# A change to a kernel

A Trainium2 kernel in raw Bass. Each change is traced through the code before it is run; then its result is given, and at the end why.

## The inputs

From the reference program:

~~~python
D_MODEL = 2048
BATCH = 1
SEQ = 128
DEPTH = 1
DEC_BATCH = 1
DEC_SEQ = 128
PAST_LEN = 128
GRID_W = 64
NORM_EPS = 1e-6
M_HEADS = 4
M_QK = 128
M_V = 256
M_CHUNK = 64
M_QK_W = M_HEADS * M_QK
M_V_W = M_HEADS * M_V
M_GATES = 4 * M_HEADS
A_HEADS = 16
A_KV = 4
A_GROUP = A_HEADS // A_KV
A_HD = 64
A_Q_W = A_HEADS * A_HD
A_KV_W = A_KV * A_HD
WINDOW = 128
ROPE_THETA = 10000.0
D_FF = 5632
N_MOD = 9
IN_SIZES = (M_QK_W, M_QK_W, M_V_W, M_V_W, M_GATES, A_Q_W, A_KV_W, A_KV_W, D_MODEL, D_MODEL)
IN_COLS = 2 * M_QK_W + 2 * M_V_W + M_GATES + A_Q_W + 2 * A_KV_W + 2 * D_MODEL
kernel_name = 'hybrid_mlstm_swa_flow_step'
~~~

The reference program's inputs, by name, type and shape:

~~~text
x_prompt: float32 [1, 128, 2048]
x_sample: float32 [1, 128, 2048]
cache_attn_k: float32 [1, 1, 128, 4, 64]
cache_attn_v: float32 [1, 1, 128, 4, 64]
state_mlstm_C: float32 [1, 1, 2, 4, 256, 128]
state_mlstm_n: float32 [1, 1, 2, 4, 128]
state_mlstm_m: float32 [1, 1, 2, 4]
c: float32 [1, 2048]
c_ctx: float32 [2048]
ada_w: float32 [1, 2048, 18432]
ada_b: float32 [1, 18432]
norm_ffn1_w: float32 [1, 2048]
ffn1_wi: float32 [1, 2048, 11264]
ffn1_wo: float32 [1, 5632, 2048]
norm_mix_w: float32 [1, 2048]
w_in: float32 [1, 2048, 8720]
mlstm_gate_b: float32 [1, 16]
mlstm_norm_w: float32 [1, 1024]
attn_q_norm_w: float32 [1, 64]
attn_k_norm_w: float32 [1, 64]
attn_sink: float32 [1, 16]
w_proj_m: float32 [1, 1024, 2048]
w_proj_a: float32 [1, 1024, 2048]
w_out: float32 [1, 2048, 2048]
norm_ffn2_w: float32 [1, 2048]
ffn2_wi: float32 [1, 2048, 11264]
ffn2_wo: float32 [1, 5632, 2048]
~~~

## The kernel

This version passes the check below. Parts that the changes do not touch are left out, as marked.

~~~python
from contextlib import ExitStack
import numpy as np
import concourse.bass as bass
from concourse import mybir
F32 = mybir.dt.float32
F32R = mybir.dt.float32r
ALU = mybir.AluOpType
ACT = mybir.ActivationFunctionType
AX = mybir.AxisListType
P = 128
D = 2048
KD = D // P
GROUPS = 2
CTX, LAT = 0, 1
TOK = GROUPS * P
# ... lines 16 to 52 left out
QT = 6
# ... lines 54 to 56 left out
Q_UNIT = (0, 6, 16, 22)
# ... lines 58 to 109 left out
def build(nc, I, O):
    ctx = ExitStack()
    with ctx:
# ... lines 113 to 127 left out
        xT_hi = place("xT_hi", [P, KD, TOK], F32R)
        xT_lo = place("xT_lo", [P, KD, TOK], F32R)
# ... lines 130 to 146 left out
        AFTER_ACC = top[0]
# ... lines 148 to 151 left out
        hT_hi = place("hT_hi", [P, 4, TOK], F32R)
        hT_lo = place("hT_lo", [P, 4, TOK], F32R)
        xm = place("xm", [P, KD, TOK], at=AFTER_ACC)
# ... lines 155 to 171 left out
        gT = place("gT", [2 * NG, TOK], at=AFTER_ROWS)
# ... lines 173 to 221 left out
        hT2_hi = place("hT2_hi", [P, 4, TOK], F32R, at=SCR + (W_AT - SCR) % 256)
        hT2_lo = place("hT2_lo", [P, 4, TOK], F32R)
        hcT_hi = place("hcT_hi", [P, KD, TOK], F32R, at=SCR + (W_AT - SCR) % 256)
        hcT_lo = place("hcT_lo", [P, KD, TOK], F32R)
# ... lines 226 to 234 left out
        ps = nc.alloc_psum_tensor("ps", [P, 8, CH], F32)
# ... lines 236 to 246 left out
        ada_sel_done, ada_cols_done = sem("ada_sel_done"), sem("ada_cols_done")
# ... lines 248 to 255 left out
        xn_dve, xn_act = sem("xn_dve"), sem("xn_act")
# ... lines 257 to 308 left out
        def _(sp):
# ... lines 310 to 331 left out
            def ffn(f, t0):
# ... lines 333 to 341 left out
                            src[:, bass.ds(j, 1), :, n * CH:(n + 1) * CH]
                        tile(ts + n, tx, s.rearrange("p a k n -> p (a k) n"))
                if f == 0:
                    def pre_tiles(first, end):
                        for n in range(first, end):
                            q, col = PRE_TILES[n]
                            tile(t0 + n, 0, rows(wi, q)[:, :, col:col + CH])
                    sp.dma_start(x[:, CTX, :], I["x_prompt"][0]).then_inc(x_landed, 16)
                    sp.dma_start(x[:, LAT, :], I["x_sample"][0]).then_inc(x_landed, 16)
                    ada_load(0)
                    sp.wait_ge(bias_zeroed, 1)
                    bias(0)
                    ada_load(1)
                    pre_tiles(0, 3)
                    ada_load(2)
                    ada_load(3)
                    pre_tiles(3, 7)
                    ada_load(4)
                    pre_tiles(7, 8)
                    ada_load(5)
# ... lines 362 to 369 stand in the diff
                with sp.Fori(2 - f, FCH - 1) as i:
                    ffn_in(i, t0 + 8, (i - 1) * 12)
                    ffn_out(i - 1, t0 + 16, (i - 1) * 12)
                ffn_in(FCH - 1, t0 + 8 + 12 * (FCH - 2), 0)
                src = wo[0].rearrange("(q k p) n -> p q k n", k=4, p=P)
                for m, (n, b) in enumerate(PAIRS):
                    tile(t0 + 16 + 12 * (FCH - 2) + m, 0, src[:, FCH - 2 + b, :, n * CH:(n + 1) * CH])
            ffn(0, U_F1 // 2)
            w_in = I["w_in"]
            for n, c in enumerate(Z_ORDER):
                at = c * CH + (NG if c >= 6 else 0)
                for q in range(4):
                    tile(U_IN // 2 + 4 * n + q, 0, rows(w_in, q)[:, :, at:at + CH])
            with sp.Fori(0, NCH) as n:
                for q in range(4):
                    tile(U_MERGE // 2 + q, n * 12, rows(w_in, q)[:, :, bass.ds(n * CH + IN_GM, CH)])
                for q in range(4):
                    tile(U_MERGE // 2 + 4 + q, n * 12, rows(w_in, q)[:, :, bass.ds(n * CH + IN_GM + D, CH)])
                for q in range(2):
                    tile(U_MERGE // 2 + 8 + q, n * 12, rows(I["w_proj_m"], q)[:, :, bass.ds((n + n) * (CH // 2), CH)])
# ... lines 390 to 509 left out
        def _(pe):
            def ada_q(c, q):
                if q == 0:
                    at_least(pe, ada_rows_done, c)
                other = isinstance(c, int) and c in (3, 5, 7) and q < 2
                if other:
                    pe.wait_ge(ada_x_landed[q], 8 * (c - 1))
                else:
                    pe.wait_ge(ada_landed[q], landed(c, q))
                w = ada_x if other else ada_w_sb
                for j in range(4):
                    mm = pe.matmul(ps[32 * j:32 * j + 32, 6, :], ctile[:, 4 * q + j, :],
                                   w[:, q, j, :], start=(q == 0), stop=(q == 3))
                mm.then_inc(ada_used, 1)
            def ada_acc(c):
                for q in range(4):
                    ada_q(c, q)
# ... lines 527 to 534 left out
            def vec_T(c, vec, done, bank):
                pe.wait_ge(ada_cols_done, c)
# ... lines 537 to 541 left out
            def ada_sel(p, c):
                pe.wait_ge(ada_rows_done, p + 1)
                at_least(pe, ada_cols_done, c)
                for b in range(4):
                    mm = pe.matmul(ps[32 * b:32 * b + 32, 7, 0:P], cst[:, C_SEL:C_SEL + 32],
                                   ada_rows_sb[:, b * P:(b + 1) * P], start=True, stop=True)
                mm.then_inc(ada_sel_done, 1)
            def ada_T(c):
                pe.wait_ge(ada_blk_ready, c + 1)
                pe.transpose(ps[:, 7, P:2 * P], ada_rows_sb[:, 0:P], ident).then_inc(ada_T_done, 1)
            def norm(s):
                for g in range(GROUPS):
                    pe.wait_ge(diag_ready, 2 * s + g + 1)
                    for j in range(8):
                        if s == 1 and g == 0 and j == 7:
                            pe.wait_ge(acc_done, ADDED + 4)
                        if s == 2 and g == 0 and j == 3:
                            pe.wait_ge(y_read, 1)
                        if g == LAT:
                            pe.wait_ge(xm_act if j % 2 else xm_ready, 4 + 8 * (s - 1) + j // 2 + 1)
                        for b in range(2):
                            k = 2 * j + b
                            mm = pe.matmul(ps[:, j, b * TOK + g * P:b * TOK + (g + 1) * P],
                                           x[:, g, k * P:(k + 1) * P], diag[:, g, :], start=True, stop=True)
                        mm.then_inc(norm_ps, 1)
            def norm0(banks):
                pe.wait_ge(diag_ready, 2)
                for j in banks:
                    for b in range(2):
                        for g in range(GROUPS):
                            k = 2 * j + b
                            mm = pe.matmul(ps[:, j, b * TOK + g * P:b * TOK + (g + 1) * P],
                                           x[:, g, k * P:(k + 1) * P], diag[:, g, :], start=True, stop=True)
                    mm.then_inc(norm_ps, 1)
            def unit(us, ux, hi, lo, kb, banks, first, last, halves=(0, 1), groups=(CTX, LAT)):
                pe.wait_ge(lo_ready, us + ux + 1)
                slot = us % SPL
                for kk in halves:
                    for g in groups:
                        a_hi = hi[:, kb + kk, g * P:(g + 1) * P]
                        a_lo = lo[:, kb + kk, g * P:(g + 1) * P]
                        out = ps[:, banks + g, :]
                        pe.matmul(out, a_hi, w_hi[:, slot, kk, :], start=(first and kk == 0), stop=False)
                        pe.matmul(out, a_hi, w_lo[:, slot, kk, :], start=False, stop=False)
                        mm = pe.matmul(out, a_lo, w_hi[:, slot, kk, :], start=False, stop=(last and kk == 1))
                if 1 in halves and LAT in groups:
                    mm.then_inc(units_done, 1)
                return mm
            def x_chunk(us, ux, banks, between=None, stage=None):
                for k in range(8):
                    if stage is not None:
                        pe.wait_ge(xT_lo_ready, 8 * stage + k + 1)
                        if k == 0:
                            pe.wait_ge(xm_act, 8 * stage + 1)
                    unit(us + k, ux, xT_hi, xT_lo, 2 * k, banks, k == 0, k == 7)
                    if between:
# ... lines 598 to 603 left out
            def ffn(f, u0, stage):
                def ffn_in(i, us, ux, ada=False):
                    def g_between(k):
                        if ada:
                            if k == 3:
                                ada_T(i + 6)
                                ada_quarter(i, 0)
                                ada_quarter(i, 1)
                    def u_between(k):
                        if ada:
                            if k == 5:
                                ada_quarter(i, 2)
                                ada_quarter(i, 3)
                                pe.wait_ge(ada_cols_done, 2 * i + 5)
# ... lines 618 to 621 left out
                    if ada:
                        pe.wait_ge(ada_cols_done, 2 * i + 4)
# ... lines 624 to 643 left out
                def h_transposes(i):
                    pe.wait_ge(h_done, FCH * f + i + 1)
                    if isinstance(i, int) and i == FCH - 1:
                        pe.wait_ge(acc_done, (ADDED + 4) * f + ADDED)
                    elif not isinstance(i, int) or i:
                        pe.wait_ge(acc_done, (ADDED + 4) * f + 4 * i)
                    for b in range(4):
                        for g in range(GROUPS):
                            mm = pe.transpose(ps[:, 4 + b // 2, (b % 2) * TOK + g * P:(b % 2) * TOK + (g + 1) * P],
                                              h[:, g, b * P:(b + 1) * P], ident)
                    mm.then_inc(hT_ps, 1)
                def prologue():
                    def pre_unit(m, half):
                        q, col = PRE_TILES[m // 2]
                        kb = 4 * q + 2 * (m % 2)
                        pe.wait_ge(xT_lo_ready, kb // 2 + 1)
                        first, last = kb == 0 or (col, kb) == (U_1, KD // 2), kb == KD - 2 or (col, kb) == (U_1, KD // 2 - 2)
                        banks = 2 if col == U_1 and q > 1 else PRE_BANKS[col]
                        return unit(u0 + m, 0, xT_hi, xT_lo, kb, banks, first, last, (half,))
                    def whole(*ms):
                        for m in ms:
# ... lines 665 to 727 stand in the diff
                    pe.wait_ge(silu_done, 2)
                    h_transposes(0)
                    ada_q(ADA_PRE, 0)
                    ada_q(ADA_PRE, 1)
                    whole(30)
                    ada_q(ADA_PRE, 2)
                    ada_q(ADA_PRE, 3)
                    whole(31)
                    ffn_out(0, u0 + 32, 0)
                    ada_sel(ADA_PRE, ADA_PRE)
                    h_transposes(1)
                if f == 0:
                    prologue()
                else:
                    ffn_in(0, u0, 0)
                    pe.wait_ge(silu_done, FCH + 1)
                    def g_between(k):
                        if k == 1:
                            h_transposes(0)
                    x_chunk(u0 + 16, 0, 0, g_between)
# ... lines 748 to 751 left out
                def last():
# ... lines 753 to 755 left out
                    for m, (n, b) in enumerate(PAIRS[:6]):
# ... lines 757 to 764 left out
                        if f == 0 and m == 0:
                            pe.wait_ge(gate_rows_ready, i - 1)
                            ada_sel(i + 7, 2 * i + 5)
                        if f == 0 and m == 1:
                            ada_T(i + 7)
                        if f == 0 and m == 2:
                            vec_T(2 * i + 6, vec_acc, VEC_Z, 6)
                    if f == 0:
                        pe.wait_ge(ada_cols_done, VCH2)
# ... lines 774 to 787 left out
                if f == 0:
                    with pe.Fori(2, FCH - 1) as i:
                        def sums():
                            pe.wait_ge(silu_done, i + 1)
                            vec_T(2 * i + 5, vec_acc, (i - 1) * VEC, 0)
                            pe.wait_ge(gate_rows_ready, i - 1)
                            ada_sel(i + 7, 2 * i + 5)
                        step(i, mid=sums)
                else:
                    with pe.Fori(1, 5) as t:
                        def between(n):
                            if n == 0:
                                vec_T(t + 4 * G3 - 1, vec_acc, t * VEC + VEC_F2, 6)
                        step(2 * t)
                        step(2 * t + 1, between)
                    pe.wait_ge(ada_cols_done, 4 * NMOD)
                    gate_T((G3,))
                last()
            pe.wait_ge(cst_landed, 16)
            pe.wait_ge(rows_landed, 80)
            pe.transpose(ps[:, 7, 0:80], colrows[:, :], cst[0:80, C_ID:C_ID + 80]).then_inc(cols_ps, 1)
            pe.wait_ge(biasrows_landed, 16)
# ... lines 810 to 829 stand in the diff
            norm(1)
            for m in range(2):
                x_chunk(U_IN + 8 * m, 0, 2 * m, None, 1 if m == 0 else None)
            pe.wait_ge(wg_ready, 1)
            for k in range(KD):
                for half, xT in enumerate((xT_hi, xT_lo)):
                    mm = pe.matmul(ps[0:2 * NG, 4, 0:TOK], wg[:, k, :, :].rearrange("p a n -> p (a n)"), xT[:, k, :],
                                   start=(k + half == 0), stop=(k == KD - 1 and half == 1))
            mm.then_inc(gT_ps, 1)
            def gate_values():
                pe.wait_ge(gT_ready, 1)
                pe.wait_ge(consts_landed, 16)
                for g in range(GROUPS):
                    mm = pe.matmul(ps[:, 5, g * NG:(g + 1) * NG], gT[:, g * P:(g + 1) * P], cst[0:2 * NG, C_TWO:C_TWO + NG],
                                   start=True, stop=True)
                mm.then_inc(gates_ps, 1)
            def gate_sums():
                pe.wait_ge(lf_ready, 1)
                for d in range(2):
                    mm = pe.matmul(ps[:, 4, 8 * d:8 * d + 8], cst[:, C_TRI + d * P:C_TRI + (d + 1) * P], lf[:, d, :],
                                   start=True, stop=True)
                mm.then_inc(b_ps, 1)
# ... lines 852 to 866 left out
            for v in range(16):
# ... lines 868 to 872 left out
                if v == 1:
                    pe.wait_ge(ada_cols_done, VCH2)
# ... lines 875 to 1024 left out
            def mixed_T(j):
# ... lines 1026 to 1034 left out
                for b in range(2):
                    k = 2 * j + b
                    o = ZV + k * P + k // 2 if k < 8 else ZAQ + (k - 8) * P
                    for g in range(GROUPS):
                        mm = pe.transpose(ps[:, (0, 1, 2, 3, 2, 3, 0, 1)[j], b * TOK + g * P:b * TOK + (g + 1) * P],
# ... lines 1040 to 1043 left out
            pe.wait_ge(ada_cols_done, VCH)
# ... lines 1045 to 1112 left out
            for j in range(8):
# ... lines 1114 to 1120 left out
                for b in range(2):
                    for g in range(GROUPS):
                        k = 2 * j + b
                        mm = pe.transpose(ps[:, j, b * TOK + g * P:b * TOK + (g + 1) * P], mix[:, g, k * P:(k + 1) * P], ident)
# ... lines 1125 to 1147 left out
        def _(act):
            chain = Chain(act, act_chain)
            def split(us, ux):
                if isinstance(ux, int) and us + ux >= U_END:
                    return
                slot = (us // 2) % RAW
                if us % 2 == 0:
                    act.wait_ge(raw_landed[slot], 16 * (us // 2 // RAW + 1) + ux * 2)
                at_least(act, units_done, us + ux - SPL + 1)
                half = us % 2
                act.copy(w_hi[:, us % SPL, :, :], raw_w[:, slot, 2 * half:2 * half + 2, :]).then_inc(hi_ready, 1)
# ... lines 1159 to 1192 left out
            def norm0_quarter(q):
                def hi(j):
                    act.copy(xT_hi[:, 2 * j:2 * j + 2, :], xm[:, 2 * j:2 * j + 2, :]).then_inc(xT_hi_ready, 1)
                split(Q_UNIT[q], 0)
# ... lines 1197 to 1199 left out
                act.wait_ge(xn_act, q + 1)
                for b in range(2):
                    for g in range(GROUPS):
                        k = 4 * q + 2 + b
                        ins = act.activation(xm[:, k, g * P:(g + 1) * P], xm[:, k, g * P:(g + 1) * P], ACT.Identity,
# ... lines 1205 to 1208 left out
                split(Q_UNIT[q] + 1, 0)
            def norm(s, sh, u0):
                base = 4 + 8 * (s - 1)
                def modulate(j, g):
                    act.wait_ge(norm_ps, norm_done(s, g, j))
                    for b in range(2):
                        k = 2 * j + b
                        ins = act.activation(xm[:, k, g * P:(g + 1) * P], ps[:, j, b * TOK + g * P:b * TOK + (g + 1) * P],
                                             ACT.Identity, scale=acol[:, k, g:g + 1], bias=adacols[:, sh * KD + k, g:g + 1])
                    ins.then_inc(xm_act, 1)
                def hi(j, done):
                    act.wait_ge(xm_act if j % 2 else xm_ready, base + done)
                    act.copy(xT_hi[:, 2 * j:2 * j + 2, :], xm[:, 2 * j:2 * j + 2, :]).then_inc(xT_hi_ready, 1)
# ... lines 1222 to 1232 left out
                if s == 1:
                    split(u0 + 2, 0)
# ... lines 1235 to 1240 left out
                split(u0 + AHEAD, 0)
# ... lines 1242 to 1244 left out
            def ffn(f, u0):
                def hT_hi_of(i):
                    act.wait_ge(hT_ps, FCH * f + i + 1)
                    act.copy(hT_hi[:].rearrange("p (a b) t -> p a (b t)", a=2), ps[:, 4:6, :]).then_inc(hT_hi_ready, 1)
                def hT2_hi_of_last():
                    act.wait_ge(hT_ps, FCH * (f + 1))
                    act.wait_ge(mac_done, VEC_Z if f == 0 else VEC_F2 + 4 * VEC)
                    act.copy(hT2_hi[:].rearrange("p (a b) t -> p a (b t)", a=2), ps[:, 4:6, :]).then_inc(hT_hi_ready, 1)
                def ffn_in(i, us, ux, ada=False, last=False, g3=None):
                    first = isinstance(i, int) and i == 0
                    for k in range(16):
                        if not isinstance(i, int) or k or i:
                            split(us + k + AHEAD, ux)
# ... lines 1258 to 1281 left out
                def step(i, ux, g3=None):
                    ffn_in(i, u0 + 16, ux, f == 0 and (not isinstance(i, int) or i > 1), False, g3)
                    for k in range(8):
                        split(u0 + 32 + k + AHEAD, ux)
# ... lines 1286 to 1288 left out
                def prologue():
                    for q in range(4):
                        norm0_quarter(q)
                        if q == 0:
                            xn_copy(3)
                        for m in range(Q_UNIT[q] + 2, Q_UNIT[q] + QT):
                            split(u0 + m, 0)
                        if q == 1:
                            act.wait_ge(units_done, u0 + 8)
                            act.copy(u1_half[:], ps[:, 4:6, :]).then_inc(u1_half_copied, 1)
                            for m in range(12, 16):
                                split(u0 + m, 0)
                    act.wait_ge(units_done, u0 + 24)
                    act.activation(sg[:], ps[:, 0:2, :], ACT.Silu).then_inc(silu_done, 1)
                    for m in range(28, 28 + AHEAD):
                        split(u0 + m, 0)
# ... lines 1305 to 1307 left out
                    for m in range(28 + AHEAD, 40 + AHEAD):
                        split(u0 + m, 0)
# ... lines 1310 to 1329 left out
                for e in range(13):
                    split(u0 + 32 + 24 * (FCH - 2) + e + AHEAD, 0)
# ... lines 1332 to 1340 left out
                if f == 0:
                    split(U_IN, 0)
# ... lines 1343 to 1347 left out
                    root(1, CTX)
                    split(U_IN + 1, 0)
            act.dma_start(cst[:, 0:C_TRI], I["consts"][:, 0:C_TRI]).then_inc(cst_landed, 16)
            for n, name in enumerate(("c_ctx", "c", "norm_ffn1_w", "norm_mix_w", "norm_ffn2_w")):
                src = I[name].rearrange("(k p) -> k p", p=P) if len(I[name].shape) == 1 else \
                    I[name].rearrange("a (k p) -> (a k) p", p=P)
                act.dma_start(colrows[16 * n:16 * n + 16, :], src).then_inc(rows_landed, 16)
            act.dma_start(biasrows[:], I["ada_b"][0:1, VCH1 * CH:].rearrange("a (k p) -> (a k) p", p=P)).then_inc(biasrows_landed, 16)
            act.wait_ge(cols_ps, 1)
            act.wait_ge(ctile_zeroed, 1)
            act.activation(ctile[:, :, 0:GROUPS].rearrange("p k g -> p g k"),
                           ps[:, 7, 0:GROUPS * KD].rearrange("p (g k) -> p g k", g=GROUPS),
                           ACT.Silu).then_inc(cond_silu, 1)
            root_table()
            act.wait_ge(x_landed, 32)
            for n in range(NCH):
                for g in range(GROUPS):
                    sumsq(0, n, g)
            for g in range(GROUPS):
                root(0, g)
            def xn_copy(n):
                j = 2 * n + 1
                act.wait_ge(norm_ps, j + 1)
                act.copy(xm[:, 2 * j:2 * j + 2, :].rearrange("p a t -> p (a t)"), ps[:, j, :]).then_inc(xn_act, 1)
            for n in range(3):
                xn_copy(n)
            ffn(0, U_F1)
            norm(1, SH2, U_IN)
            act.wait_ge(wg_landed, 16)
            act.copy(wg[:, :, 0, :], wg_raw[:]).then_inc(wg_hi_ready, 1)
            def evict(n):
                c, banks = Z_ORDER[n], (0, 2, 0, 2, 6, 6, 6, 4, 6)[n]
                act.wait_ge(units_done, U_IN + 8 * n + 8)
                src = ps[:, banks:banks + 2, :]
                if c in (2, 3):
                    o = ZV + 2 * (c - 2) * VW
                    dst = Z[:, :, o:o + 2 * VW].rearrange("p g (h v) -> p g h v", h=2)[:, :, :, 0:MV]
                    src = src.rearrange("p g (h v) -> p g h v", h=2)
                else:
                    o = c * CH + (MH if c > 3 else 0)
                    dst = Z[:, :, o:o + CH]
                act.activation(dst, src, ACT.Sigmoid if c in (4, 5) else ACT.Copy).then_inc(z_copied, 1)
            for v in range(32):
                if v:
                    split(U_IN + v + AHEAD, 0)
                if 1 <= v <= 4:
                    ada_tile(VCH, v - 1, v - 1)
                if v == 10:
                    act.wait_ge(consts_landed, 16)
                    act.copy(ident_r[:], cst[:, C_ID:C_ID + P])
                    act.copy(mask_r[:].rearrange("p d t -> p (d t)"), cst[:, C_MASK:C_MASK + 2 * P]).then_inc(masks_ready, 1)
# ... lines 1399 to 1419 left out
            def sv_copy(p):
                if p == 0:
                    act.wait_ge(CT_ps, 4)
                for n in range(2 * p, 2 * p + 2):
                    act.wait_ge(sv_ps, n + 1)
                    act.copy(num[:, n, :], ps[:, 2 + n % 2, 0:MV + 1]).then_inc(sv_copied, 1)
# ... lines 1426 to 1437 left out
            def mixed_hi(j):
                act.wait_ge(hcT_ps, j + 1)
                act.copy(hcT_hi[:, 2 * j:2 * j + 2, :].rearrange("p a t -> p (a t)"),
                         ps[:, (0, 1, 2, 3, 2, 3, 0, 1)[j], :]).then_inc(hcT_hi_ready, 1)
            m_tiles, m_landed = [ada_m[q % 2][:] for q in range(4)], [ada_m_landed[q % 2] for q in range(4)]
            for b in range(64):
                split(U_B + b + AHEAD, 0)
                if b in (60, 62):
                    ada_vec(VCH + 1, m_tiles, m_landed, ((b - 60) // 2,), VEC_M)
                if b == 0:
                    for n in range(2):
                        act.wait_ge(qkT_ps, n + 1)
                        act.copy(qkT[:, n, :, :].rearrange("p h t -> p (h t)"), ps[:, n, :]).then_inc(qkT_copied_act, 1)
                if b == 2:
                    for n in range(2):
                        act.wait_ge(CT_ps, n + 1)
                        act.copy(CT[:, 2 * n:2 * n + 2, 0:MV], ps[:, 4 + n, :].rearrange("p (a v) -> p a v", a=2)).then_inc(CT_copied_act, 1)
# ... lines 1455 to 1458 left out
                if b == 15:
                    act.wait_ge(inter_added, 8)
                    for n in range(2):
                        act.wait_ge(state_ps, n + 1)
                        act.copy(c_new[:, 0, 4 * n:4 * n + 4, :].rearrange("p a k -> p (a k)"), ps[:, 2 + n, :]).then_inc(state_copied_act, 1)
# ... lines 1464 to 1478 left out
                if b in (30, 31, 37):
# ... lines 1480 to 1485 left out
                    act.copy(k_dup[:, n, :, :, :], src.rearrange("p (k d) -> p k d", d=HD).unsqueeze(2).to_broadcast([P, AKV, 2, HD])
                                    ).then_inc(k_dup_ready, 1)
                if b == 38:
                    for n in range(4):
                        act.wait_ge(atT_ps, n + 1)
                        act.copy(qT[:, n // 2, 4 * (n % 2):4 * (n % 2) + 4, :].rearrange("p a t -> p (a t)"),
# ... lines 1492 to 1508 left out
            def blocks_hi(hi, src_ps, done):
                for j in range(8):
                    act.wait_ge(src_ps, j + 1)
                    act.copy(hi[:, 2 * j:2 * j + 2, :].rearrange("p a t -> p (a t)"), ps[:, j, :]).then_inc(done, 1)
            def merge(n, ux):
                for k in range(24):
                    split(U_MERGE + k + AHEAD, ux)
# ... lines 1516 to 1534 left out
            for k in range(8 * NCH - 3):
                split(U_OUT + k + AHEAD, 0)
# ... lines 1537 to 1549 left out
            for n in range(AHEAD):
                split(U_F2 + n, 0)
# ... lines 1552 to 1554 left out
        def _(dve):
            chain = Chain(dve, dve_chain)
            def split(us, ux):
                if isinstance(ux, int) and us + ux >= U_END:
                    return
                slot, half = (us // 2) % RAW, us % 2
                dve.wait_ge(hi_ready, us + ux + 1)
                dve.tensor_tensor(w_lo[:, us % SPL, :, :], raw_w[:, slot, 2 * half:2 * half + 2, :],
                                  w_hi[:, us % SPL, :, :].bitcast(F32), ALU.subtract).then_inc(lo_ready, 1)
            def ada_rows(c, par, uses):
                dve.wait_ge(ada_used, 4 * c + 4)
                dve.wait_ge(bias_landed[par], uses)
                at_least(dve, ada_T_done, c)
                dve.tensor_tensor(ada_rows_sb[:], ps[:, 6, :], ada_bias[:, par, :], ALU.add).then_inc(ada_rows_done, 1)
# ... lines 1569 to 1572 left out
            def ada_blk(c):
                dve.wait_ge(ada_sel_done, c + 1)
                dve.tensor_copy(ada_rows_sb[:, 0:P], ps[:, 7, 0:P]).then_inc(ada_blk_ready, 1)
            def ada_cols(p, c=None):
                dve.wait_ge(ada_T_done, p + 1)
                at = c if c is not None else PRE_CHUNKS[p] if p < ADA_PRE else p
                dve.tensor_copy(adacols[:, bass.ds(4 * at, 4), :],
                                ps[:, 7, P:2 * P].rearrange("p (b x) -> p b x", x=32)[:, :, 0:GROUPS]).then_inc(ada_cols_done, 1)
            def sum_cols(c, n, bank, bias, done=None):
                dve.wait_ge(ada_cols_done, c if done is None else done)
# ... lines 1583 to 1586 left out
                dve.tensor_tensor(adacols[:, bass.ds(4 * c, 4), :], small[:, 48:56].rearrange("p (g b) -> p b g", g=GROUPS),
                                  bias.unsqueeze(2).to_broadcast([P, 4, GROUPS]),
                                  ALU.add).then_inc(ada_cols_done, 1)
# ... lines 1590 to 1602 left out
                    scale = ctile[:, k, g:g + 1]
                    if n < 2:
                        ins = dve.tensor_scalar(acc[:, g, :], w, scale, None, ALU.mult)
                    else:
                        dve.wait_ge(mac_done, base + n - 1)
                        ins = dve.scalar_tensor_tensor(acc[:, g, :], w, scale, acc[:, g, :], ALU.mult, ALU.add)
                    ins.then_inc(mac_done, 1)
            def scale(s, sc):
                dve.wait_ge(ada_cols_done, 4 * (sc + 1))
                dve.scalar_tensor_tensor(
                    acol[:], adacols[:, sc * KD:(sc + 1) * KD, :], 1.0,
                    normw[:, s, :].unsqueeze(2).to_broadcast([P, KD, GROUPS]), ALU.add, ALU.mult).then_inc(acol_ready, 1)
            def variance(s, g, squares):
                dve.wait_ge(sumsq_ready, 2 * NCH * s + squares)
                chain(dve.tensor_reduce(small[:, 8 + g:9 + g], small[:, 4 * g:4 * g + NCH], AX.X, ALU.add))
                dve.tensor_scalar(small[:, 10 + g:11 + g], small[:, 8 + g:9 + g], 1.0 / D, EPS, ALU.mult, ALU.add).then_inc(var_ready, 1)
            def diagonal(s, g):
                dve.wait_ge(root_ready, 2 * s + g + 1)
                chain(dve.reciprocal(small[:, 14 + g:15 + g], small[:, 12 + g:13 + g]))
                dve.tensor_scalar(diag[:, g, :], ident, small[:, 14 + g:15 + g], None, ALU.mult).then_inc(diag_ready, 1)
            def xn_copy(n):
                j = 2 * n
                dve.wait_ge(norm_ps, j + 1)
                dve.tensor_copy(xm[:, 2 * j:2 * j + 2, :].rearrange("p a t -> p (a t)"), ps[:, j, :]).then_inc(xn_dve, 1)
            def low(j, at):
                dve.wait_ge(xT_hi_ready, at)
                dve.tensor_tensor(xT_lo[:, 2 * j:2 * j + 2, :], xm[:, 2 * j:2 * j + 2, :],
                                  xT_hi[:, 2 * j:2 * j + 2, :].bitcast(F32), ALU.subtract).then_inc(xT_lo_ready, 1)
            def norm0_quarter(q):
                ks = slice(4 * q, 4 * q + 4)
                dve.wait_ge(ada_cols_done, 2 * q + 2)
                dve.scalar_tensor_tensor(
                    acol[:, ks, :], adacols[:, SC1 * KD + 4 * q:SC1 * KD + 4 * q + 4, :], 1.0,
                    normw[:, 0, ks].unsqueeze(2).to_broadcast([P, 4, GROUPS]), ALU.add, ALU.mult).then_inc(acol_ready, 1)
                dve.wait_ge(acol_ready, q + 1)
                dve.wait_ge(xn_dve, q + 1)
                for b in range(2):
                    for g in range(GROUPS):
                        k = 4 * q + b
                        ins = dve.tensor_scalar(xm[:, k, g * P:(g + 1) * P], xm[:, k, g * P:(g + 1) * P],
                                                acol[:, k, g:g + 1], adacols[:, SH1 * KD + k, g:g + 1], ALU.mult, ALU.add)
                ins.then_inc(xm_ready, 1)
                split(Q_UNIT[q], 0)
                low(2 * q, 2 * q + 1)
                if q == 0:
                    xn_copy(3)
                dve.wait_ge(xm_act, q + 1)
                low(2 * q + 1, 2 * q + 2)
                split(Q_UNIT[q] + 1, 0)
            def norm(s, sh, u0):
                def modulate(j, g):
                    dve.wait_ge(norm_ps, norm_done(s, g, j))
                    for b in range(2):
                        k = 2 * j + b
                        ins = dve.tensor_scalar(xm[:, k, g * P:(g + 1) * P], ps[:, j, b * TOK + g * P:b * TOK + (g + 1) * P],
# ... lines 1658 to 1672 left out
                split(u0 + 1, 0)
                modulate(4, LAT)
                lows(2, 3)
                split(u0 + 2, 0)
                modulate(6, LAT)
                lows(4, 5)
                split(u0 + 3, 0)
                lows(6, 7)
            def ffn(f, u0):
# ... lines 1682 to 1696 left out
                def ffn_in(i, us, ux, ada=None, g3=None):
                    first = isinstance(i, int) and i == 0
                    for k in range(16):
                        if k or not first:
                            split(us + k + AHEAD, ux)
                        if not first and k == (2 if isinstance(i, int) and i == 1 else 0):
                            hT_lo_of(i - 1)
                        if ada is not None:
                            if k == 4:
                                ada_cols(i + 6, 2 * i + 4)
# ... lines 1707 to 1715 left out
                def ffn_out(j, us, ux, ada=None, g3=None):
                    for k in range(8):
                        if ada is not None and k == 7:
                            sum_cols(2 * j + 7, j, 0, biascol1[:, bass.ds(8 * j - 8, 4)])
                        split(us + k + AHEAD, ux)
                        if ada is not None:
                            i = j + 1
                            if k == 0:
                                gates_copy((G1,), j)
                                ada_rows(i + 7, 1, 16 * i + 48)
# ... lines 1726 to 1738 left out
                        if ada is not None and k == 7:
                            ada_blk(j + 8)
                def last(ada):
# ... lines 1742 to 1759 left out
                    for e in range(13):
                        split(e0 + e + AHEAD, 0)
                        if f == 0:
                            if e == 0:
                                gates_copy((G1,), i - 1)
                                ada_rows(i + 7, 1, 16 * i + 48)
                                d_products(i, 16)
                            if e == 3:
                                ada_blk(i + 7)
                            if e == 4:
                                ada_cols(i + 7, 2 * i + 6)
# ... lines 1771 to 1778 left out
                        if e in (7, 9):
                            dve.wait_ge(acc_done, done + e // 2 - 2)
                            gated(e // 2 - 3).then_inc(x_updated, 1)
                        if e == 10:
                            chain(gated(3))
                    added(2)
                    dve.wait_ge(acc_done, done + 3)
                    gated(2).then_inc(x_updated, 1)
                    dve.wait_ge(ctx_done, 2 * f + 1)
                    chain(fourth_gated(CTX))
                    fourth_added(CTX)
                    if f == 0:
                        scale(1, SC2)
                        split(U_IN, 0)
                        variance(1, CTX, 2 * NCH - 1)
                        diagonal(1, CTX)
                    dve.wait_ge(units_done, e0 + 16)
                    fourth_gated(LAT).then_inc(acc_done, 1)
                    dve.wait_ge(acc_done, done + 4)
                    fourth_added(LAT)
# ... lines 1799 to 1811 stand in the diff
                    dve.tensor_tensor(h[:], sg[:], ps[:, 2:4, :], ALU.mult).then_inc(h_done, 1)
                    for m in range(29, 28 + AHEAD):
                        split(u0 + m, 0)
                    c = ADA_PRE
                    for m in range(28 + AHEAD, 32 + AHEAD):
                        split(u0 + m, 0)
                        if m == 33:
                            hT_lo_of(0)
                    ada_rows(c, 0, 16 * (c // 2 + 1))
                    dve.wait_ge(units_done, u0 + 32)
                    dve.wait_ge(u1_half_copied, 1)
                    dve.tensor_tensor(u1_half[:], u1_half[:], ps[:, 2:4, :], ALU.add).then_inc(u1_summed, 1)
                    dve.wait_ge(silu_done, 2)
                    dve.wait_ge(hT_ps, 1)
                    dve.wait_ge(u1_summed, 1)
                    dve.tensor_tensor(h[:], sg[:], u1_half[:], ALU.mult).then_inc(h_done, 1)
                    ffn_out(0, u0 + 32, 0)
                    ada_blk(c)
                if f == 0:
                    prologue()
# ... lines 1832 to 1850 left out
            dve.memset(ctile[:], 0.0).then_inc(ctile_zeroed, 1)
            dve.wait_ge(ctile_zeroed, 1)
            dve.memset(ctile[:, 0, 16:17], 1.0).then_inc(one_ready, 1)
            dve.memset(adacols[:, G1 * KD:(G1 + 1) * KD, :], 0.0)
            dve.memset(m0_row[:], 0.0)
            dve.memset(apad[:], 0.0)
            for t in scan:
                ins = dve.memset(t[:], NEG)
            ins.then_inc(zeroed, 1)
            dve.wait_ge(cols_ps, 1)
            dve.wait_ge(cond_silu, 1)
            dve.tensor_copy(normw[:].rearrange("p s k -> p (s k)"), ps[:, 7, 32:80]).then_inc(biascol_copied, 1)
            dve.wait_ge(cols_ps, 2)
            dve.tensor_copy(biascol1[:], ps[:, 5, 0:72]).then_inc(biascol_copied, 1)
            dve.tensor_copy(biascol[:], ps[:, 5, 72:108]).then_inc(biascol_copied, 1)
            dve.wait_ge(biascol_copied, 3)
            for g in range(GROUPS):
                variance(0, g, 2 * NCH)
            for g in range(GROUPS):
                diagonal(0, g)
            for n in range(2):
                xn_copy(n)
            ada_rows(0, 0, 16)
            xn_copy(2)
            ada_blk(0)
            ada_cols(0)
            ada_rows(1, 1, 16)
            ada_blk(1)
            ada_cols(1)
            ffn(0, U_F1)
            norm(1, SH2, U_IN)
            dve.wait_ge(xT_lo_ready, 16)
            dve.memset(Z[:, :, ZV:ZO].rearrange("p g (h v) -> p g h v", h=MH)[:, :, :, MV:VW], 1.0).then_inc(ones_ready, 1)
            dve.wait_ge(wg_hi_ready, 1)
            dve.tensor_tensor(wg[:, :, 1, :], wg_raw[:], wg[:, :, 0, :].bitcast(F32), ALU.subtract).then_inc(wg_ready, 1)
            H = P // 2
            HN = AH + AKV
            Zqk = Z[:, :, ZAQ:ZAV]
            gate = gates[:].rearrange("p g (d i h) -> p i d g h", d=2, i=2)
            i_pre, f_pre = gate[:, 0], gate[:, 1]
            def by_dgh(t):
                return t.rearrange("p d (g h) -> p d g h", g=GROUPS)
            def gate_values():
                dve.wait_ge(misc_landed, 16 * 10)
                dve.wait_ge(gates_ps, 1)
                chain(dve.tensor_tensor(gates[:], ps[:, 5, 0:GROUPS * NG].rearrange("p (g n) -> p g n", g=GROUPS),
                                        gateb[:].unsqueeze(1).to_broadcast([P, GROUPS, NG]), ALU.add))
                absf_v = absf[:].rearrange("p (d g h) -> p d g h", d=2, g=GROUPS)
                for d in range(2):
# ... lines 1900 to 1932 left out
            for v in range(32):
                if v:
                    split(U_IN + v + AHEAD, 0)
# ... lines 1936 to 1938 left out
                if v == 16:
                    dve.wait_ge(gT_ps, 1)
                    dve.tensor_copy(gT[:], ps[0:2 * NG, 4, 0:TOK]).then_inc(gT_ready, 1)
# ... lines 1942 to 2035 left out
            for b in range(64):
# ... lines 2037 to 2042 left out
                split(U_B + b + AHEAD, 0)
# ... lines 2044 to 2136 left out
            def merge(n, ux):
                for k in range(24):
                    split(U_MERGE + k + AHEAD, ux)
# ... lines 2140 to 2155 left out
            for n in range(NCH):
                for k in range(8 if n < NCH - 1 else 5):
                    split(U_OUT + 8 * n + k + AHEAD, 0)
# ... lines 2159 to 2179 left out
            split(U_F2, 0)
# ... lines 2181 to 2207 left out
~~~

## The check

Each version is built for the chip and then run in the instruction-level simulator with its race detector on. The run must end, and the outputs must be finite and agree with the reference within bounds. A version can fail by a data race, a semaphore race, a deadlock, NaN or inf, wrong values, a read of memory that it has not written, or a refusal by the build. The simulator fills memory that was never written with NaN and refuses most reads of bytes that still belong to an earlier tile.

## Change 1, to the kernel above

~~~diff
--- before.py
+++ after.py
@@ -362,8 +362,9 @@
                     pre_tiles(8, 11)
                     ada_load(6)
                     ada_load(7)
-                    pre_tiles(11, 16)
+                    pre_tiles(11, 15)
                     ada_load(ADA_PRE)
+                    pre_tiles(15, 16)
                     ffn_out(0, t0 + 16, 0)
                 else:
                     ffn_in(0, t0, 0)
@@ -665,63 +666,63 @@
                             pre_unit(m, 0)
                             mm = pre_unit(m, 1)
                         return mm
-                    def under_two(c, m):
+                    def closing(c, m):
                         pre_unit(m, 0)
                         ada_sel(c, c)
                         pre_unit(m, 1)
                         ada_T(c)
-                        whole(m + 1)
+                    def change(c):
+                        ada_sel(c, c)
+                        ada_q(c + 1, 0)
+                        ada_T(c)
                     whole(0)
                     pe.wait_ge(xn_dve, 4)
+                    ada_q(2, 0)
                     whole(1)
-                    ada_q(2, 0)
+                    ada_q(2, 1)
                     whole(2)
-                    ada_q(2, 1)
-                    whole(3)
                     ada_q(2, 2)
+                    pre_unit(3, 0)
                     ada_q(2, 3)
+                    pre_unit(3, 1)
                     pe.wait_ge(xn_act, 4)
-                    pre_unit(4, 0)
-                    ada_sel(2, 2)
-                    ada_q(3, 0)
-                    ada_T(2)
-                    pre_unit(4, 1)
-                    ada_q(3, 1)
-                    ada_q(3, 2)
-                    ada_q(3, 3)
+                    change(2)
+                    for r in range(1, 4):
+                        ada_q(3, r)
+                    closing(3, 4)
                     whole(5)
-                    ada_sel(3, 3)
-                    ada_T(3)
-                    whole(6, 7, 8, 9)
+                    whole(6, 7)
                     ada_q(4, 0)
+                    whole(8)
+                    ada_q(4, 1)
+                    whole(9)
+                    ada_q(4, 2)
                     whole(10)
-                    ada_q(4, 1)
-                    whole(11)
+                    ada_q(4, 3)
+                    pre_unit(11, 0)
+                    change(4)
+                    pre_unit(11, 1)
+                    ada_q(5, 1)
                     pe.wait_ge(u1_half_copied, 1)
                     whole(12)
-                    ada_q(4, 2)
-                    ada_q(4, 3)
-                    pre_unit(13, 0)
-                    ada_sel(4, 4)
-                    pre_unit(13, 1)
-                    ada_q(5, 0)
-                    ada_T(4)
-                    for r in range(1, 4):
-                        ada_q(5, r)
-                    under_two(5, 14)
-                    for m in range(16, 20):
-                        whole(m)
-                        ada_q(6, m - 16)
-                    pre_unit(20, 0)
-                    ada_sel(6, 6)
-                    ada_q(7, 0)
-                    ada_T(6)
+                    ada_q(5, 2)
+                    ada_q(5, 3)
+                    closing(5, 13)
+                    whole(14, 15)
+                    whole(16)
+                    ada_q(6, 0)
+                    whole(17)
+                    ada_q(6, 1)
+                    whole(18)
+                    ada_q(6, 2)
+                    pre_unit(19, 0)
+                    ada_q(6, 3)
+                    pre_unit(19, 1)
+                    change(6)
                     for r in range(1, 4):
                         ada_q(7, r)
-                    pre_unit(20, 1)
-                    ada_sel(7, 7)
+                    closing(7, 20)
                     whole(21)
-                    ada_T(7)
                     whole(22, 23, 24, 25, 26, 27)
                     pe.wait_ge(h_done, 1)
                     whole(28, 29)
@@ -810,20 +811,21 @@
             pe.transpose(ps[:, 5, 0:108], biasrows[:, :], cst[0:108, C_ID:C_ID + 108]).then_inc(cols_ps, 1)
             pe.wait_ge(cond_silu, 1)
             pe.wait_ge(one_ready, 1)
-            ada_q(0, 0)
-            ada_q(0, 1)
-            norm0(range(4))
-            ada_q(0, 2)
+            for r in range(3):
+                ada_q(0, r)
+            norm0(range(2))
             ada_q(0, 3)
-            norm0(range(4, 5))
+            norm0(range(2, 3))
             pe.wait_ge(biascol_copied, 3)
             ada_sel(0, 0)
-            norm0(range(5, 6))
+            norm0(range(3, 4))
             ada_T(0)
-            ada_acc(1)
+            for r in range(3):
+                ada_q(1, r)
+                norm0(range(4 + r, 5 + r))
+            ada_q(1, 3)
             ada_sel(1, 1)
             ada_T(1)
-            norm0(range(6, 7))
             pe.wait_ge(ada_cols_done, 2)
             norm0(range(7, 8))
             ffn(0, U_F1, 0)
@@ -1799,13 +1801,18 @@
                 def prologue():
                     for q in range(4):
                         norm0_quarter(q)
-                        for m in range(Q_UNIT[q] + 2, Q_UNIT[q] + QT if q != 1 else Q_UNIT[2]):
+                        even, odd = 2 * q + 2, 2 * q + 3
+                        for m in range(Q_UNIT[q] + 2, Q_UNIT[q] + (6, 6, 4, 6)[q]):
                             split(u0 + m, 0)
                         if q < 3:
-                            for c in range(2 * q + 2, 2 * q + 4):
-                                ada_rows(c, c % 2, 16 * (c // 2 + 1))
-                                ada_blk(c)
-                                ada_cols(c)
+                            ada_rows(even, 0, 16 * (even // 2 + 1))
+                            ada_blk(even)
+                            ada_cols(even)
+                            for m in (12, 13, 14, 15) if q == 1 else (20, 21) if q == 2 else ():
+                                split(u0 + m, 0)
+                            ada_rows(odd, 1, 16 * (odd // 2 + 1))
+                            ada_blk(odd)
+                            ada_cols(odd)
                     split(u0 + 28, 0)
                     dve.wait_ge(units_done, u0 + 26)
                     dve.wait_ge(silu_done, 1)
~~~

### Trace

1. Inventory, in diff order.
 - SP `ffn`: `pre_tiles(11, 16)` is cut into `pre_tiles(11, 15)`, `ada_load(ADA_PRE)`, `pre_tiles(15, 16)`. This touches the raw_w slots, the ada weight tile and their landed semaphores.
 - PE `prologue`: `under_two` becomes `closing` and `change`. The ada_q, ada_sel and ada_T calls for chunks 2 to 7 move among units 0 to 21. This touches banks 6 and 7 and the unit banks 0 to 5.
 - PE main: chunks 0 and 1 are reinterleaved with norm0. The norm0 order is now 0,1 / 2 / 3 / 4,5,6 / 7. This touches all eight banks, norm_ps, ada_used, ada_sel_done and ada_T_done.
 - DVE `prologue`: splits 12..15 and 20,21 move between the even and the odd chunk's rows.
 No hunk touches the DVE main stream around `ada_rows(0, 0, 16)`, nor the ACT stream.

2. SP hunk. Tiles 0..14 are issued, then `ada_load(ADA_PRE)`, then tile 15. The bodies of `tile` and `ada_load` are left out. The waits inside the load could newly hold tile 15 back, and units 30 and 31 need that tile. PE has `ada_q(ADA_PRE, 0)` and `ada_q(ADA_PRE, 1)` before `whole(30)`, so the load is wanted first anyway. The load's own waits would be for earlier chunks, whose PE uses all stand before unit 22. Nothing printed closes a cycle here.

3. PE main, the new sequence with its counts. After `cond_silu` and `one_ready`:
 - ada_q(0,0), (0,1), (0,2): ada_used = 3.
 - norm0(0,1): waits `diag_ready` 2, norm_ps = 2.
 - ada_q(0,3): ada_used = 4.
 - norm0(2): norm_ps = 3.
 - wait biascol_copied 3, then ada_sel(0,0), which waits ada_rows_done 1.
 - norm0(3): norm_ps = 4.
 - ada_T(0): `pe.wait_ge(ada_blk_ready, c + 1)`, so 1.
 - only then ada_q(1,0) and norm0(4), which would make norm_ps = 5.

4. The DVE stream against it, unchanged and printed. After two variances and two diagonals:
 - `xn_copy(0)`: j = 0, waits norm_ps 1. Met.
 - `xn_copy(1)`: j = 2, waits norm_ps 3. PE reaches 3 after ada_q(0,3), before any wait that depends on the DVE beyond biascol_copied and diag_ready. Met.
 - `ada_rows(0, 0, 16)`: ada_used 4 is met and ada_rows_done becomes 1, so ada_sel(0,0) passes.
 - `xn_copy(2)`: j = 4, `dve.wait_ge(norm_ps, j + 1)`, so norm_ps 5.
 - `ada_blk(0)`: raises ada_blk_ready to 1.

5. Can DVE's wait for norm_ps 5 be met? PE has issued four norm0 banks, and each gives one increment (`mm.then_inc(norm_ps, 1)` sits in the `j` loop, outside the `b` loop). So norm_ps is 4 while PE sits in ada_T(0). The fifth comes from `norm0(range(4 + r, 5 + r))` with r = 0, behind that wait in PE's stream. The only other printed source of norm_ps is `norm(s)`, which comes later still on PE.

6. Can PE's wait for ada_blk_ready 1 be met from elsewhere? The printed increment is in `ada_blk`, whose first call is `ada_blk(0)`, after `xn_copy(2)` in DVE program order. A wait on a queue holds what follows it: the Trainium skill describes the VectorE queue as strict FIFO, with TensorE pulling forward only weight loads and never matmuls. So PE waits for DVE's block copy, and DVE waits for PE's bank 4. That is a closed cycle which no DMA or ACT event breaks.

7. The same pair in the old order, as a check of the counts. norm0(0..3) gave 4 and `norm0(range(4, 5))` gave 5, both before ada_sel(0,0), and norm0(5) came before ada_T(0). So DVE's xn_copy(2) was satisfied and ada_blk(0) followed. The counts agree with a passing old version, and the new order leaves ada_T(0) one bank short.

8. Is a race met before the stall? Bank 7 is written by ada_sel(0,0). Its earlier readers are the ctile activation, covered by cond_silu, and the normw copy, covered by biascol_copied 3. Bank 5 held the bias transposes and is not rewritten before the stall. Banks 0 to 3 are fresh: ACT's copies of banks 1 and 3 wait for norm_ps 2 and 4, and DVE's of banks 0 and 2 for 1 and 3. Bank 6 is read by ada_rows(0) after ada_used 4 and is not rewritten before ada_q(1,0). No race stands ahead of the hang.

9. The loop for chunk 1, if it were reached. r = 0, 1, 2 gives ada_q(1,0), norm0(4), ada_q(1,1), norm0(5), ada_q(1,2), norm0(6), and then ada_q(1,3). `ada_q` accumulates into `ps[32 * j:32 * j + 32, 6, :]`, while norm0(6) writes all 512 columns of bank 6 with start=True. By the Trainium skill's PSUM page, a start matmul clears the written bits of the bank in its quadrants and overwrites. The first three quarters of chunk 1 would be lost, and ada_q(1,3) would add onto normalised x, spoiling both the chunk and DVE's xn_copy(3) of bank 6. This is a second fault, but it lies behind the stall.

10. Prologue hunks, PE against DVE. DVE does splits 0..5, then rows 2. PE needs units 0..3 before change(2), so lo_ready reaches 4 in time. closing(3,4) runs pre_unit(4,0) with split 4 done, and its ada_sel waits for ada_rows(3), after ada_cols(2). Then splits 6..11, rows 4, splits 12..15, rows 5: change(4) sits inside unit 11, and closing(5,13) needs splits 12 and 13, done before rows 5. Next come splits 16..19, rows 6, splits 20 and 21, rows 7: change(6) follows unit 19, and closing(7,20) needs split 20. This order is consistent. In change(c), ada_q(c+1,0) rewrites bank 6 after waiting for ada_rows_done c+1, by which time rows c have been read. The ring depth SPL is left out, so ACT's back pressure cannot be counted.

11. Weighing. The cycle PE ada_T(0) → ada_blk_ready 1 → DVE xn_copy(2) → norm_ps 5 → PE norm0(4) is certain on every schedule and comes near the start. The bank 6 overwrite is real but later. The forecast is that the run stops in a deadlock before any output is written.

Verdict before the run: it deadlocks (chance of passing: 2 in 100).

### Result

The version deadlocked.

~~~text
DeadlockException: Deadlock detected!
simulate(): machine quiescent with 14 timeline(s) still parked — deadlock:
  Core 0: PE waits for DVE, DVE waits for PE.
  The program has branches, so an instruction said to be still to come may never run.
  Core 0: PE is stuck at I-1099 (Matmult, kernel.py:552): ada_blk_ready (Sem138) is 0 and must be >= 1. DVE I-9443 (TensorCopy, kernel.py:1577) would add 1, but comes 1 instruction after I-9441, where DVE is stuck; 10 more instructions would add to it.
  Core 0: DVE is stuck at I-9441 (TensorCopy, kernel.py:1628): nor
~~~

## Trying a fix

Step 6 holds: PE stands at ada_T(0) with ada_blk_ready 0, needing 1; DVE at line 1628, likely xn_copy(2), its text cut. Bank 4 must precede ada_T(0). Step 9's bank 6 overwrite needs norm0(6) after ada_sel(1, 1); bank 5 may stay inside chunk 1.

~~~diff
--- before.py
+++ after.py
@@ -819,12 +819,13 @@
             pe.wait_ge(biascol_copied, 3)
             ada_sel(0, 0)
-            norm0(range(3, 4))
+            norm0(range(3, 5))
             ada_T(0)
             for r in range(3):
                 ada_q(1, r)
-                norm0(range(4 + r, 5 + r))
+            norm0(range(5, 6))
             ada_q(1, 3)
             ada_sel(1, 1)
             ada_T(1)
+            norm0(range(6, 7))
             pe.wait_ge(ada_cols_done, 2)
             norm0(range(7, 8))
~~~

norm_ps reaches 5 before PE waits in ada_T(0), so xn_copy(2) and ada_blk(0) can run. Bank 6 is rewritten only after ada_sel(1, 1) has waited for ada_rows_done 2, and norm_ps still rises in bank order. Bank 5 follows biascol_copied 3. The remaining risk is the reordered prologue, never reached so far: its printed waits close no cycle, but SPL, RAW and the body of ada_load are left out. Chance of passing: 83 in 100.

The patched version passed the check.

The pass confirms the reordered chunk 0 and 1 work together with the SP and prologue hunks, none tested alone; the patched version was not run on a chip. The patch cures both faults and gives up the interleave of banks 4 and 6 with chunk 1. "Bank 4 must precede ada_T(0)" holds only for the unchanged DVE order: moving `xn_copy(2)` behind `ada_cols(0)` would also break the cycle, with bank 6 still to mend.

## Why change 1 failed

The deciding rule comes from the code's counts together with the Trainium skill's in-order queues: VectorE is strict FIFO and TensorE's matmuls keep program order. Before the change, `norm0(range(4, 5))` stood ahead of `ada_sel(0, 0)`. A chip would therefore hang too (not run).

The second fault was never run by itself. Its rule is that no start matmul may write a bank, in the quadrants of an open accumulation, between the quarters of that accumulation; before the change `norm0(range(6, 7))` followed `ada_T(1)`.

The trace in hindsight. Steps 3 to 6 decided it, and their counts of 4 against 5 recount correctly. One detail is false, step 4: "before any wait that depends on the DVE beyond biascol_copied and diag_ready". PE also waits for `one_ready` from DVE, and `biascol_copied` is waited for only after `norm0(range(2, 3))`; both `xn_copy` waits are met all the same.

Step 9's second fault stands by the code, not run, but one detail is false: "ada_q(1,3) would add onto normalised x". Each of the four start matmuls of norm0(6) clears the bits of the whole bank in its quadrants, so only the last one's columns 384 to 511 keep theirs. `ada_q(1, 3)` would add there and overwrite columns 0 to 383; chunk 1 and bank 6 are spoiled either way. The patched version avoids this by placing norm0(6) after `ada_T(1)`.

Step 2 rested on the left-out bodies of `tile` and `ada_load`, and step 10 on left-out `SPL` and `PRE_TILES`. The failing run stopped before the prologue and settled neither. The patched version keeps both sets of hunks and passed, so in the simulator neither closes a cycle there.

To carry over. When matmul work on one in-order queue is reordered around a wait, recount each semaphore at that wait against the unchanged order of the consumer's queue, and look for a consumer wait standing before the increment that the producer needs. Then check that no moved start matmul lands in a bank and quadrant whose accumulation is still open.
